# A change to a kernel

A Trainium2 kernel in raw Bass. Each change is traced through the code before it is run; then its result is given, and at the end why.

## The inputs

From the reference program:

~~~python
D_MODEL = 1024
BATCH = 1
SEQ = 512
DEPTH = 1
DEC_BATCH = 1
DEC_SEQ = 512
PAST_LEN = 128
GRID_W = 64
HEAD_DIM = 64
N_Q_HEADS = 8
N_KV_HEADS = 2
Q_GROUP = N_Q_HEADS // N_KV_HEADS
ATTN_W = N_Q_HEADS * HEAD_DIM
KV_W = N_KV_HEADS * HEAD_DIM
LRU_W = D_MODEL - ATTN_W
LRU_BLOCKS = 8
LRU_BLOCK_DIM = LRU_W // LRU_BLOCKS
CONV_W = 4
LRU_C = 8.0
N_EXPERTS = 16
EXPERT_CAPACITY_FACTOR = 2
D_EXPERT = D_MODEL
Q_BLOCK = 128
ROPE_THETA = 10000.0
EPS = 1e-6
IN_W = ATTN_W + 2 * KV_W + 2 * LRU_W
kernel_name = "hybrid_gqa_rglru_ec_moe_encoder"
_drawn_inputs = setup_inputs
def setup_inputs(seed: int = 0) -> dict:
    key = jax.random.key(seed)
    ks = jax.random.split(key, 20)
    f32 = jnp.float32
    nrm = lambda k, shape, s: jax.random.normal(k, shape, f32) * s
    u = jax.random.uniform(ks[12], (DEPTH, 2, LRU_W), f32, minval=0.9, maxval=0.999)
    a_base = u ** (1.0 / LRU_C)
    lam = jnp.log(a_base) - jnp.log1p(-a_base)
    return {
        "x_prompt": nrm(ks[0], (BATCH, SEQ, D_MODEL), 1.0),
        "x_sample": nrm(ks[1], (DEC_BATCH, DEC_SEQ, D_MODEL), 1.0),
        "norm1_g": 1.0 + nrm(ks[2], (DEPTH, D_MODEL), 0.02),
        "w_in": nrm(ks[3], (DEPTH, D_MODEL, IN_W), D_MODEL ** -0.5),
        "q_norm_g": 1.0 + nrm(ks[4], (DEPTH, HEAD_DIM), 0.02),
        "k_norm_g": 1.0 + nrm(ks[5], (DEPTH, HEAD_DIM), 0.02),
        "conv_w": nrm(ks[6], (DEPTH, CONV_W, LRU_W), CONV_W ** -0.5),
        "conv_b": nrm(ks[7], (DEPTH, LRU_W), 0.02),
        "lru_w_r": nrm(ks[8], (DEPTH, 2, LRU_BLOCKS, LRU_BLOCK_DIM, LRU_BLOCK_DIM), LRU_BLOCK_DIM ** -0.5),
        "lru_b_r": nrm(ks[9], (DEPTH, 2, LRU_W), 0.02),
        "lru_w_i": nrm(ks[10], (DEPTH, 2, LRU_BLOCKS, LRU_BLOCK_DIM, LRU_BLOCK_DIM), LRU_BLOCK_DIM ** -0.5),
        "lru_b_i": nrm(ks[11], (DEPTH, 2, LRU_W), 0.02),
        "lru_lambda": lam,
        "w_out": nrm(ks[13], (DEPTH, D_MODEL, D_MODEL), D_MODEL ** -0.5),
        "norm2_g": 1.0 + nrm(ks[14], (DEPTH, D_MODEL), 0.02),
        "router_w": nrm(ks[15], (DEPTH, D_MODEL, N_EXPERTS), D_MODEL ** -0.5),
        "exp_w_gate": nrm(ks[16], (DEPTH, N_EXPERTS, D_MODEL, D_EXPERT), D_MODEL ** -0.5),
        "exp_w_up": nrm(ks[17], (DEPTH, N_EXPERTS, D_MODEL, D_EXPERT), D_MODEL ** -0.5),
        "exp_w_down": nrm(ks[18], (DEPTH, N_EXPERTS, D_EXPERT, D_MODEL), D_EXPERT ** -0.5),
    }
def setup_inputs(seed=0):
    import zlib
    import numpy as np
    out = dict(_drawn_inputs(seed))
    spreads = {}
    factors = {'norm1_g': 3.412,
     'q_norm_g': 8.0,
     'k_norm_g': 8.0,
     'lru_b_r': 8.0,
     'lru_b_i': 7.82,
     'norm2_g': 3.828}
    for name, (base, spread) in spreads.items():
        noise = np.random.default_rng([zlib.crc32(name.encode()), seed]).standard_normal(out[name].shape)
        drawn = base * np.exp(spread * noise) if base else spread * noise
        out[name] = __import__('jax').numpy.asarray(drawn.astype(out[name].dtype))
    for name, factor in factors.items():
        out[name] = (out[name] * factor).astype(out[name].dtype)
    return out
~~~

## The kernel

This version passes the check below. Parts that the changes do not touch are left out, as marked.

~~~python
from contextlib import ExitStack
import concourse.bass as bass
from concourse import mybir
F32 = mybir.dt.float32
F32R = mybir.dt.float32r
U32 = mybir.dt.uint32
ALU = mybir.AluOpType
ACT = mybir.ActivationFunctionType
AX_X = mybir.AxisListType.X
P = 128
SEQS = 2
GRID_W = 64
ROPE_THETA = 10000.0
EPS = 1e-6
LRU_C = 8.0
CONV_LEFT = 2
def layer_program(nc, x0, x1, norm1_g, w_in, q_norm_g, k_norm_g, conv_w, conv_b, lru_w_r, lru_b_r,
                  lru_w_i, lru_b_i, lru_lambda, w_out, norm2_g, router_w, w_gate, w_up, w_down,
                  rope_cos, rope_sin, y):
    S, D = x0.shape[1], x0.shape[2]
    T = SEQS * S
    NB = T // P
    BPS = S // P
    KC = D // P
    HD = q_norm_g.shape[1]
    LRU_W = lru_lambda.shape[2]
    CT = LRU_W // P
    ATTN_W = D - LRU_W
    HQ = ATTN_W // HD
    KV_W = (w_in.shape[2] - ATTN_W - 2 * LRU_W) // 2
    QKV = ATTN_W + 2 * KV_W
    TAPS = conv_w.shape[1]
    BD = lru_w_r.shape[3]
    KVH = KV_W // HD
    E = router_w.shape[2]
    CAP = 2 * S // E
    assert SEQS * CAP == P and HD * 2 == P
    h2_rows = nc.dram_tensor("h2_rows", (T, D), F32, kind="Internal").ap()
    GW = 256
    XR0, GATE0 = QKV, QKV + LRU_W
    GROUPS = [("xr", 0, XR0), ("q", 0, 0), ("xr", 2, XR0 + GW), ("q", 1, GW), ("kv", 0, 2 * GW),
              ("gate", 0, GATE0), ("gate", 2, GATE0 + GW)]
    KV_G = 4
    NG = len(GROUPS)
    GATE_G = NG - 2
    JOBS = 4
    ctx = ExitStack()
    sem = lambda name: ctx.enter_context(nc.semaphore(name))
    base = -(-nc.sbuf_base // 64) * 64
    K = 1024
    def at(name, offset, shape, dt):
        return nc.alloc_sbuf_tensor_at(name, shape, dt, offset=base + offset)
# ... lines 53 to 56 left out
    SM = 2560
# ... lines 58 to 63 left out
    V_CONVW, V_CONVB, V_BR, V_BI, V_LAM = 0, 16, 20, 28, 36
    lru_out = at("lru_out", SM, [P, CT, T], F32)
    q_nat = at("q_nat", SM + 16 * K, [P, 2, NB, GW], F32)
# ... lines 67 to 69 left out
    hT_hi = at("hT_hi", R1, [P, KC, T], F32R)
    hT_lo = at("hT_lo", R1 + 32 * K, [P, KC, T], F32R)
# ... lines 72 to 74 left out
    XP = S + TAPS - 1
    xr_pad = at("xr_pad", R1 + 104 * K, [P, 2, SEQS, XP], F32)
    R2 = R1 + 104 * K + 8256
    assert 2 * SEQS * XP * 4 <= 8256
# ... lines 79 to 86 left out
    mult = [at(f"mult{d}", R3 + (16 + 16 * d) * K, [P, T], F32) for d in range(2)]
    def ib_of(ct, d):
        return (ib, mult)[ct % 2][d]
    def mult_of(ct, d):
        return (mult, ib)[ct % 2][d]
    xc_hi = at("xc_hi", SM + 12 * K, [P, T], F32R)
    xc_lo = [at(f"xc_lo{ct}", SM + 8 * K if ct < CT - 1 else R1 + 104 * K, [P, T], F32R) for ct in range(CT)]
    x_nat = at("x_nat", R3, [P, NB, D], F32)
    g1b = at("g1b", SM, [P, D], F32)
# ... lines 96 to 101 left out
    VW = (2 * KVH + 1) * HD
    v_hi = at("v_hi", R1 + 80 * K, [P, NB, VW], F32R)
    v_lo = at("v_lo", R1 + 90 * K, [P, NB, VW], F32R)
    QK = ATTN_W + KV_W
    NH = HQ + KVH
    cos_sin = at("cos_sin", SM + 8 * K, [P, 2, BPS, HD], F32)
    gains = at("gains", SM + 10 * K, [P, 2, HD], F32)
    tab = at("tab", R2 + 6 * K, [P, 4, BPS, HD], F32)
    turned = at("turned", R2 + 10 * K, [P, 2 * GW], F32)
    R4 = R3 + 36 * K
    qk_sq = [at(f"qk_sq{i}", o, [P, 2 * GW], F32) for i, o in enumerate((R4, R2 + 12 * K))]
    qk_stat = at("qk_stat", R4 + 2 * K, [P, 4, NB * NH], F32)
    assert R2 + 14 * K <= R3 and R4 + 2 * K + 16 * NB * NH <= nc.sbuf_usable_end - base
    PROB_SLOTS = 10
# ... lines 116 to 124 left out
    QUIET = R1 + 48 * K
# ... lines 126 to 131 left out
    aff_stat = at("aff_stat", R5 + 512 + 768, [P, 3, NB], F32)
    mixL_hi = at("mixL_hi", R1 + 32 * K, [P, CT, T], F32R)
    mixL_lo = at("mixL_lo", SM, [P, CT, T], F32R)
    wo_at = [SM + 16 * K + 8 * K * k for k in range(3)] + [R1 + 102 * K + 8 * K * k for k in range(3)] + [
        R1 + 64 * K + 8 * K * k for k in range(2)]
# ... lines 137 to 153 left out
    SPLIT = 6
# ... lines 155 to 167 left out
    bank = nc.alloc_psum_tensor("bank", [P, 8, 512], F32)
# ... lines 169 to 177 left out
    proj_done = sem("proj_done")
    xr_out, gate_out, q_out, kv_out = sem("xr_out"), sem("gate_out"), sem("q_out"), sem("kv_out")
    vec_t, vec_copied = sem("vec_t"), sem("vec_copied")
    dve_step, sp_exp_done, lru_c_done = sem("dve_step"), sem("sp_exp_done"), sem("lru_c_done")
    bd_loaded, bd_hi_done, bd_lo_done = sem("bd_loaded"), sem("bd_hi_done"), sem("bd_lo_done")
    xc_done, xc_hi_done, xc_lo_done = sem("xc_done"), sem("xc_hi_done"), sem("xc_lo_done")
    gates_done, sigm_done, gated = sem("gates_done"), sem("sigm_done"), sem("gated")
    exps_done, tanh_done, mult2_done, root_done, scan_done = (
        sem("exps_done"), sem("tanh_done"), sem("mult2_done"), sem("root_done"), sem("scan_done"))
# ... lines 187 to 207 left out
    aff_shifted, aff_exp_done, aff_done, affT_done = sem("aff_shifted"), sem("aff_exp_done"), sem("aff_done"), sem("affT_done")
    stacked_done, stackedT_done, routed = sem("stacked_done"), sem("stackedT_done"), sem("routed")
    pad_zeroed = sem("pad_zeroed")
    gate_loaded = [sem(f"gate_loaded{i}") for i in range(4)]
    down_loaded = [sem(f"down_loaded{i}") for i in range(4)]
    up_loaded = [sem(f"up_loaded{i}") for i in range(4)]
    row_hi, row_lo, row_used = sem("row_hi"), sem("row_lo"), sem("row_used")
    idx_copied, xs_loaded, xsT_done, xsT_hi_done, xsT_lo_done = (
        sem("idx_copied"), [sem(f"xs_loaded{i}") for i in range(2)], sem("xsT_done"), sem("xsT_hi_done"), sem("xsT_lo_done"))
    silu_done, hid_done, hidT_done, hidT_hi_done, hidT_lo_done = (
        sem("silu_done"), sem("hid_done"), sem("hidT_done"), sem("hidT_hi_done"), sem("hidT_lo_done"))
    ys_done, scattered, ys_free = sem("ys_done"), sem("scattered"), sem("ys_free")
    gather_ready, scatter_ready = sem("gather_ready"), sem("scatter_ready")
    SEMS_OF = {"xr": xr_out, "gate": gated, "q": q_out, "kv": kv_out}
    BY_CHANNEL = (0, 2, 1, 3)
    ORDER = [(g, BY_CHANNEL[j] if GROUPS[g][0] == "xr" and g else j) for g in range(NG) for j in range(JOBS)]
    FIRST_OF = {g: next(n for n, job in enumerate(ORDER) if job[0] == g) for g in range(NG)}
    LAST_OF = {g: max(n for n, job in enumerate(ORDER) if job[0] == g) for g in range(NG)}
    def evacuated(n):
        kind = GROUPS[ORDER[n][0]][0]
        return SEMS_OF[kind], sum(GROUPS[g][0] == kind for g, _ in ORDER[:n + 1])
    HALF = S // 2
    steps = [("square_x", 0), ("norm_x", 0), ("square_x", 1), ("norm_x", 1), ("turn_x", 0), ("turn_x", 1),
             ("w_hi", 0, 0), ("w_lo", 0, 0), ("hi_x", 0), ("lo_x", 0), ("w_hi", 0, 1), ("w_lo", 0, 1)]
    for b in range(2, NB + 1):
        if b < NB:
            steps += [("square_x", b), ("norm_x", b)]
        steps += [("hi_x", b - 1), ("lo_x", b - 1)]
        if b < NB:
            steps.append(("turn_x", b))
        if b == 3:
            steps.append(("vectors",))
        if b == 6:
            steps += [("w_hi", 1), ("w_lo", 1)]
        steps.append(("project_pair", b - 2))
        if b == 6:
            steps += [("empty", 0), ("empty", 1)]
    steps += [("project_pair", NB - 1), ("empty", 2), ("conv", 0)]
    LRU_AT = {}
    LRU_FROM = (5, 9, 13, 17)
    def lru_at(n, *steps_in):
        LRU_AT.setdefault(n, []).extend(steps_in)
    UNITS_Q, UNITS_QK = 2 * JOBS, 2 * JOBS + SEQS
# ... lines 251 to 253 left out
    for ct, c in enumerate(LRU_FROM):
        lru_at(c + 1, ("gates", ct, 0))
        lru_at(c + 2, ("gates", ct, 1))
        lru_at(c + 3, ("decay", ct))
        if ct < CT - 1:
            lru_at([8, 12, 16][ct], ("conv", ct + 1))
        lru_at(c + 4, ("scan", ct))
    PREPARE = ("square", "sum", "rstd", "rotate", "norm", "hi", "lo")
    for u, n in enumerate((14, 14, 17, 18, 19, 20), 4):
        lru_at(n, ("square", u), ("sum", u), *([("rotate", u)] if u < UNITS_QK - 1 else []))
    NORM_ORDER = (0, 1, 4, 5, 8, 2, 3, 6, 7, 9)
    BATCHES = ((0, JOBS), (JOBS, UNITS_QK))
    for batch, n in enumerate((13, 21)):
        lru_at(n, ("rstd", batch))
    for u, n in zip(NORM_ORDER, (21, 21, 21, 21, 21, 24, 24, 25, 25)):
        lru_at(n, ("norm", u))
    for b, n in enumerate((22, 22, 23, 23)):
        lru_at(n, ("hi", b), ("lo", b))
    lru_at(26, *[(stage, n) for stage in ("transpose", "out") for n in range(BPS)])
    for n in range(NG * JOBS):
        g, j = ORDER[n]
        if n >= JOBS:
            steps.append(("project", n))
        first = [step for step in LRU_AT.get(n, []) if step[0] in ("scan",)]
        steps += first
        if n >= JOBS:
            steps.append(("empty", n - 1))
        for w in range(2, NG):
            if n == FIRST_OF[w] - 3:
                steps += [("w_hi", w), ("w_lo", w)]
        steps += [step for step in LRU_AT.pop(n, []) if step not in first]
    steps.append(("empty", NG * JOBS - 1))
    assert not LRU_AT
    HEADS = SEQS * HQ
    UNITS = HEADS * BPS
    T_LAG, V_LAG = 6, 8
    USES = 3
    TURNS = [(b, i) for i in (2, 0, 1) for b in range(BPS)] + [(b, i) for b in range(BPS, NB) for i in (2, 0, 1)]
    EARLY = USES * BPS
    attn = [("transpose", BPS + n) for n in range(BPS)] + [("out", BPS + n) for n in range(BPS)] + [("exp_table", 0)]
    beside = {2: [('v', 0)], 3: [('rotate', 9)], 4: [('norm', 9)], 6: [('hi', 4)], 7: [('lo', 4)], 10: [('hi', 5)], 11: [('lo', 5)], 15: [('hi', 6)], 16: [('lo', 6)], 22: [('hi', 7)], 23: [('lo', 7)]}
    for n in range(2 * BPS, USES * NB):
        at_slot = n - 2 * BPS + 1 if n < EARLY else 10 + (n - EARLY) * 5 // 3
        beside.setdefault(at_slot, []).append(("transpose", n))
        beside.setdefault(at_slot + 1, []).append(("out", n))
    WO_EARLY = 6
    SPLIT_FROM = UNITS // 2 + 2
    for n in range(2 * (WO_EARLY + CT)):
        at_slot = SPLIT_FROM + ((7 * n + 1) // 3 if n < 2 * WO_EARLY else 3 * (n - 2 * WO_EARLY) + 1)
        beside.setdefault(at_slot, []).append(("split_hi", n))
        beside.setdefault(at_slot + 2, []).append(("split_lo", n))
    for u in range(UNITS + V_LAG + 2):
        attn.append(("slot", u))
        attn += beside.get(u, [])
        k = u - (UNITS + 2)
        if 0 <= k < WO_EARLY:
            attn.append(("project_out", k))
    def pair_set(b):
        return b if b < BPS else BPS + b % 2
    def turn_bank(n):
        return 4 + n % BPS if n < EARLY else 7
    def turn_out(n):
        return (qkT_out_a, qkT_out_v)[n % 2], n // 2 + 1
    def turn_to(n):
        b, i = TURNS[n]
        s, tok = b // BPS, slice((b % BPS) * P, (b % BPS + 1) * P)
        return qT[:, s, 4 * i:4 * i + 4, tok] if i < 2 else kT[:, s, :, :, tok].rearrange("p g v t -> p (g v) t")
    def last_turn(b):
        return max(n for n, turn in enumerate(TURNS) if turn[0] == b)
    def unit_ready(u):
        last = (2 * (u // JOBS) + 1, u % JOBS) if u < UNITS_Q else (KV_G, 2 * (u - UNITS_Q) + 1)
        return evacuated(ORDER.index(last))
    def unit(u):
        if u < UNITS_Q:
            return q_nat[:, u // JOBS, 2 * (u % JOBS):2 * (u % JOBS) + 2, :].rearrange("p b c -> p (b c)")
        return kv_nat[:, 0, BPS * (u - UNITS_Q):BPS * (u - UNITS_Q + 1), :].rearrange("p b c -> p (b c)")
    def batch_cols(n):
        return slice(8 * BATCHES[n][0], 8 * BATCHES[n][1])
    def q_heads(b):
        return q_nat[:, :, b, :].rearrange("p g (h d) -> p g h d", d=HD)
    def k_heads(b):
        return kv_nat[:, 0, b, :].rearrange("p (h d) -> p h d", d=HD)
    def units_before(b):
        return 5 if b < BPS else UNITS_QK
    PAIRS_ONE_BANK = 3
    def out_bank(pair):
        return 6 if pair < PAIRS_ONE_BANK or pair % 2 == 0 else 7
    def pair_cols(head):
        kv = head % HQ // (HQ // KVH)
        first = 2 * HD * kv + (HD if head % 2 == 0 else 0)
        return slice(first, first + 2 * HD)
    def v_of(v):
        return v[:, :, HD:HD + 2 * HD * KVH].rearrange("p b (g w) -> p b g w", g=KVH)[:, :, :, 0:HD]
    def v_in(v):
        return v[:, 1, :, :].rearrange("p b (g w) -> p b g w", g=KVH)
    block = ctx.enter_context(nc.Block())
    @block.sync
    def _(sp):
# ... lines 352 to 354 left out
        def load_bd(ct):
            for d in range(2):
                for m, w in enumerate((lru_w_r, lru_w_i)):
                    for n in range(P // BD):
                        sp.dma_start(bd_raw[n * BD:(n + 1) * BD, 2 * d + m, n * BD:(n + 1) * BD],
                                      w[0, d, ct * (P // BD) + n, :, :]).then_inc(bd_loaded, 16)
        def load_w(g):
            col = GROUPS[g][2]
            sp.dma_start(w_raw[:, :, :], w_in[0, :, col:col + GW].rearrange("(k p) n -> p k n", p=P)).then_inc(wraw_loaded, 16)
        def load_tables():
            sp.dma_start(cos_sin[:, 0, :, :], rope_cos.rearrange("(b p) d -> p b d", p=P)).then_inc(tabs_loaded, 16)
            sp.dma_start(cos_sin[:, 1, :, :], rope_sin.rearrange("(b p) d -> p b d", p=P)).then_inc(tabs_loaded, 16)
            for i, g in enumerate((q_norm_g, k_norm_g)):
                sp.dma_start(gains[:, i, :], g[0:1, :].to_broadcast([P, HD])).then_inc(tabs_loaded, 16)
        def load_x(b):
            src = (x0 if b < BPS else x1)[0, (b % BPS) * P:(b % BPS + 1) * P, :]
            sp.dma_start(x_nat[:, b, :], src).then_inc(x_loaded[b], 16)
        load_x(0)
        sp.dma_start(g1b[:, :], norm1_g[0:1, :].to_broadcast([P, D])).then_inc(g1_loaded, 16)
        load_x(1)
        first = w_in[0, :, GROUPS[0][2]:GROUPS[0][2] + GW].rearrange("(k p) n -> p k n", p=P)
        for part in range(2):
            ks = slice(part * KC // 2, (part + 1) * KC // 2)
            sp.dma_start(w_raw[:, ks, :], first[:, ks, :]).then_inc(w0_loaded[part], 16)
        for b in range(2, BPS):
            load_x(b)
        sp.dma_start(w1_raw[:, :, :], w_in[0, :, GROUPS[1][2]:GROUPS[1][2] + GW].rearrange("(k p) n -> p k n", p=P)).then_inc(w1_loaded, 16)
        for at_row, rows_in in rows:
            sp.dma_start(vec_rows[at_row:at_row + rows_in.shape[0], :], rows_in).then_inc(vec_loaded, 16)
# ... lines 384 to 387 left out
        load_bd(0)
        for g in range(2, NG):
            if g == 2:
                sp.wait_ge(w0_lo_done, 2)
            else:
                sp.wait_ge(wlo_done, g - 1)
            load_w(g)
            if 1 <= g - 1 < CT:
                sp.wait_ge(bd_lo_done, g - 1)
                load_bd(g - 1)
        def load_wo(k):
            sp.dma_start(wo_raw[k][:, :], w_out[0, k * P:(k + 1) * P, :]).then_inc(wo_loaded[k], 16)
# ... lines 400 to 412 left out
        def load(raw, i, w, e, loaded):
            sp.dma_start(raw[:, i, :, :], w[0, e, 2 * i * P:2 * (i + 1) * P, :].rearrange("(r p) n -> p r n", p=P)
                         if isinstance(e, int) else
                         w[0, bass.ds(e, 1), 2 * i * P:2 * (i + 1) * P, :].rearrange("o (r p) n -> p (o r) n", p=P)).then_inc(loaded[i], 16)
# ... lines 417 to 464 left out
    def _(pool):
        pool.memset(ident[:, :], 0.0).then_inc(ident_zeroed, 1)
        pool.memset(eps, EPS).then_inc(pool_ready, 1)
        pool.memset(bd_raw[:, :, :], 0.0).then_inc(pool_ready, 1)
        pool.memset(xr_pad[:, :, :, 0:CONV_LEFT], 0.0).then_inc(pool_ready, 1)
        pool.memset(xr_pad[:, :, :, CONV_LEFT + S:XP], 0.0).then_inc(pool_ready, 1)
        pool.wait_ge(ident_zeroed, 1)
        pool.affine_select(out=ident[:, :], in_=ident[:, :], compare_op=ALU.not_equal, fill=1.0, base=0,
# ... lines 473 to 479 left out
        pool.tensor_scalar(tab[:, 0:2, :, :], tab[:, 0:2, :, :], HD ** -0.5, 1.0, ALU.mult, ALU.mult).then_inc(tabs_done, 1)
        pool.wait_ge(proj_done, NG * JOBS)
        for v in (v_hi, v_lo):
            pool.memset(v[:, :, :].bitcast(F32).rearrange("p b (g d) -> p b g d", d=HD)[:, :, 0::2, :], 0.0).then_inc(v_zeroed, 1)
# ... lines 484 to 515 left out
        def scatter_step(e, copied):
            pool.tensor_copy(idx_now[:, 2:3], idx_all[:, bass.ds(e, 1)] if not isinstance(e, int) else idx_all[:, e:e + 1]).then_inc(idx_copied, 1)
            pool.wait_ge(idx_copied, copied)
            pool.wait_ge(ys_done, e + 2)
            pool.sem_inc(scatter_ready, 1)
            pool.indirect_dma_start(y, bass.IndirectOffsetOnAxis(ap=idx_now[:, 2:3], axis=0), ys[:, :], None, compute_op=ALU.add).then_inc(scattered, 16)
            pool.wait_ge(scattered, e * 16 + 16)
            pool.sem_inc(ys_free, 1)
# ... lines 524 to 537 left out
    def _(act):
        def prepare(kind, n=0):
# ... lines 540 to 548 left out
            elif kind == "hi":
                act.wait_ge(qk_norm_done, units_before(n))
                if n >= BPS:
                    act.wait_ge(rotated, UNITS_QK)
                    act.wait_ge(gates_done, 2 * CT)
                if n >= BPS + 2:
                    act.wait_ge(qkT_done, last_turn(n - 2) + 1)
                act.activation(q_pair[pair_set(n)][:, :, 0, :].rearrange("p (g h) d -> p g h d", g=2).bitcast(F32R), q_heads(n), ACT.Copy)
                act.activation(k_pair[pair_set(n)][:, :, 0, :, :].bitcast(F32R), k_heads(n).unsqueeze(2).to_broadcast([P, KVH, 2, HD]),
                               ACT.Copy).then_inc(qk_hi_done, 1)
        def turn_act(n):
            if n % 2 == 0:
                act.wait_ge(qkT_done, n + 1)
                if n < BPS:
                    act.wait_ge(wlo_done, NG - 1)
                act.activation(turn_to(n), bank[:, turn_bank(n), :].rearrange("p (h t) -> p h t", h=4), ACT.Copy).then_inc(qkT_out_a, 1)
        act.wait_ge(pool_ready, 1)
        act.activation(small[:, 122:123], eps, ACT.Sqrt)
        for step in steps:
# ... lines 568 to 574 left out
            elif kind == "hi_x":
                b, = arg
                for h in range(2):
                    act.wait_ge(xt_done, 2 * b + h + 1)
                    act.activation(hT_hi[:, 4 * h:4 * h + 4, b * P:(b + 1) * P],
                                   bank[:, 4 + 2 * (b % 2) + h, :].rearrange("p (k t) -> p k t", k=4), ACT.Copy).then_inc(ht_hi_done, 1)
            elif kind == "w_hi" and len(arg) == 2:
                part = arg[1]
                ks = slice(part * KC // 2, (part + 1) * KC // 2)
                act.wait_ge(w0_loaded[part], 16)
                act.activation(w_hi[:, 0, ks, :], w_raw[:, ks, :], ACT.Copy).then_inc(w0_hi_done, 1)
            elif kind == "w_hi":
                g, = arg
                if g == 1:
                    act.wait_ge(w1_loaded, 16)
                else:
                    act.wait_ge(wraw_loaded, 16 * (g - 1))
                if g >= 2:
                    act.wait_ge(proj_done, LAST_OF[g - 2] + 1)
                act.activation(w_hi[:, g % 2, :, :], (w1_raw if g == 1 else w_raw)[:, :, :], ACT.Copy).then_inc(whi_done, 1)
            elif kind == "softplus":
                act.wait_ge(sp_abs_done, 1)
                act.activation(sp_exp, sp_abs, ACT.Exp, scale=-1.0).then_inc(sp_exp_done, 1)
            elif kind == "empty":
                nth, = arg
                g, j = ORDER[nth]
                what, c0, _ = GROUPS[g]
                act.wait_ge(proj_done, nth + 1)
                if what == "gate":
                    act.activation(bank[:, nth % 4, :], bank[:, nth % 4, :], ACT.Gelu_apprx_tanh).then_inc(gate_out, 1)
                elif what == "xr":
                    if c0:
                        act.wait_ge(xc_done, c0 + j % 2 - 1)
                    act.activation(xr_pad[:, j % 2, j // 2, CONV_LEFT:CONV_LEFT + S], bank[:, nth % 4, :], ACT.Copy).then_inc(xr_out, 1)
                elif what == "q":
                    act.activation(q_nat[:, c0, 2 * j:2 * j + 2, :], bank[:, nth % 4, :].rearrange("p (b n) -> p b n", b=2),
                                   ACT.Copy).then_inc(q_out, 1)
                else:
                    act.activation(kv_nat[:, :, 2 * j:2 * j + 2, :].rearrange("p s b c -> p b s c"),
                                   bank[:, nth % 4, :].rearrange("p (b s c) -> p b s c", b=2, s=2), ACT.Copy).then_inc(kv_out, 1)
            elif kind == "conv":
                ct, = arg
                act.wait_ge(bd_loaded, 8 * 16 * (ct + 1))
                if ct:
                    act.wait_ge(gates_done, 2 * ct)
                act.activation(bd_hi[:, :, :], bd_raw[:, :, :], ACT.Copy).then_inc(bd_hi_done, 1)
                act.wait_ge(xc_done, ct + 1)
                act.activation(xc_hi[:, :], xc[:, :], ACT.Copy).then_inc(xc_hi_done, 1)
            elif kind == "gates":
                ct, d = arg
                act.wait_ge(gates_done, 2 * ct + d + 1)
                if ct:
                    act.wait_ge(mult2_done, 2 * (ct - 1) + d + 1)
                act.activation(rt[d][:, :], bank[:, 4:6, :].rearrange("p a b -> p (a b)"), ACT.Sigmoid,
                               bias=vecs[:, V_BR + CT * d + ct:V_BR + CT * d + ct + 1]).then_inc(sigm_done, 1)
                if ct:
                    act.wait_ge(scaled, 2 * (ct - 1) + d + 1)
                act.activation(ib_of(ct, d)[:, :], bank[:, 6:8, :].rearrange("p a b -> p (a b)"), ACT.Sigmoid,
                               bias=vecs[:, V_BI + CT * d + ct:V_BI + CT * d + ct + 1]).then_inc(sigm_done, 1)
            elif kind == "decay":
                ct, = arg
                act.wait_ge(sigm_done, 4 * ct + 4)
                act.wait_ge(gates_done, 2 * ct + 2)
                act.wait_ge(lru_c_done, 1)
                if ct:
                    act.wait_ge(scan_done, ct)
                for d in range(2):
                    c = CT * d + ct
                    act.activation(decay[d][:, :], rt[d][:, :], ACT.Exp, scale=neg_c[:, c:c + 1])
                    act.activation(mult_of(ct, d)[:, :], rt[d][:, :], ACT.Exp, scale=neg_2c[:, c:c + 1]).then_inc(exps_done, 1)
# ... lines 645 to 655 left out
        def split_wo_hi(k, half):
            cols = slice(half * D // 2, (half + 1) * D // 2)
            act.wait_ge(wo_loaded[k], 16)
            act.activation(wo_hi[k][:, cols], wo_raw[k][:, cols], ACT.Copy).then_inc(wo_hi_done, 1)
        act.wait_ge(scan_done, CT)
        for kind, n in attn:
            if kind == "hi":
                prepare(kind, n)
            elif kind == "v":
                act.wait_ge(proj_done, NG * JOBS)
                act.activation(v_of(v_hi), v_in(kv_nat), ACT.Copy).then_inc(v_hi_done, 1)
            elif kind == "out":
                turn_act(n)
            elif kind == "exp_table":
                act.activation(small[:, 122:123], eps, ACT.Exp)
            elif kind == "split_hi":
                if n < 2 * WO_EARLY:
                    split_wo_hi(n // 2, n % 2)
                else:
                    i, cols = (n - 2 * WO_EARLY) // 2, slice(n % 2 * S, (n % 2 + 1) * S)
                    act.wait_ge(scores_done, BPS * HQ)
                    act.wait_ge(gated, SEQS * CT)
                    act.activation(mixL_hi[:, i, cols], lru_out[:, i, cols], ACT.Copy).then_inc(mixL_hi_done, 1)
            elif kind == "slot":
                u, t, v = n, n - T_LAG, n - V_LAG - 1
                if v >= 0 and v % (2 * BPS) == 2 * BPS - 1:
# ... lines 682 to 684 left out
                    act.activation(mixA_hi[:, head % HQ // 2, head // HQ * S:(head // HQ + 1) * S], bank[:, out_bank(pair), :],
                                   ACT.Copy).then_inc(mixA_hi_done, 1)
                if t == 0:
                    act.wait_ge(qkT_done, EARLY)
                if 0 <= t < UNITS:
                    act.wait_ge(probT_done, t + 1)
                    if t >= BPS:
                        act.wait_ge(pv_done, t - BPS + 1)
                    act.activation(probT_hi[:, t % BPS, :], bank[:, 2 + t % BPS, :], ACT.Copy).then_inc(probT_hi_done, 1)
                if u < UNITS:
                    if u == 4:
                        act.wait_ge(gated, SEQS * CT)
                    act.wait_ge(max_done, u + 1)
                    if u >= PROB_SLOTS:
# ... lines 699 to 704 left out
        for b in range(NB + 1):
# ... lines 706 to 715 left out
            if b:
                c = b - 1
                for h in range(2):
# ... lines 719 to 721 left out
                    act.activation(h2T[:, c % 2, 4 * h:4 * h + 4, :], bank[:, 4 + h, :].rearrange("p (k t) -> p k t", k=4),
                                   ACT.Copy).then_inc(h2T_out, 1)
        act.wait_ge(aff_shifted, 1)
        act.activation(aff_e[:, :, :], aff_e[:, :, :], ACT.Exp).then_inc(aff_exp_done, 1)
        def hi_row(first, m, raw, loaded, value, j, inc=1):
            row, back = first + (8 * m + j), 8 * m + j - (SPLIT - 1)
            act.wait_ge(loaded[j // 2], value)
            if isinstance(row, int) and 16 <= row < 19:
                act.wait_ge(row_used, row - 11)
            elif not isinstance(row, int) or row >= SPLIT:
                act.wait_ge(row_used, first + back if back >= 0 else first - -back)
            act.activation(e_hi[:, (8 * m + j) % SPLIT, :], raw[:, j // 2, j % 2, :], ACT.Copy).then_inc(row_hi, inc)
        def turn_hi(out, done, count, out_done):
            for h in range(2):
                act.wait_ge(done, count + (h + 1))
                act.activation(out[:, 4 * h:4 * h + 4, :], bank[:, 6 + h, :].rearrange("p (k t) -> p k t", k=4), ACT.Copy).then_inc(out_done, 1)
        def silu_of(e, used):
            act.wait_ge(row_used, used)
            act.activation(silu[:, :], bank[:, 0:2, :].rearrange("p a b -> p (a b)"), ACT.Silu).then_inc(silu_done, 1)
        def results(e):
            act.wait_ge(ys_free, e + 1)
            act.activation(ys[:, :], bank[:, 4:6, :].rearrange("p a b -> p (a b)"), ACT.Copy,
                           scale=gate_all[:, e:e + 1] if isinstance(e, int) else gate_all[:, bass.ds(e, 1)]).then_inc(ys_done, 1)
        def step_hi(e, parity):
            n = (e + 1) * 24
            for j in range(8):
                hi_row(n, 0, raw_gate, gate_loaded, (e + 2) * 16, j)
            turn_hi(hidT_hi, hidT_done, e * 2, hidT_hi_done)
            for j in range(8):
                hi_row(n, 1, raw_down, down_loaded, (e + 1) * 16, j)
                if j == 5:
                    act.wait_ge(hid_done, e + 1)
                    silu_of(e + 1, n + 8)
            return n
        act.sem_inc(ys_done, 1)
        act.wait_ge(outproj_done, NB)
# ... lines 758 to 767 left out
        def step_act(e, parity, more):
            n = step_hi(e, parity)
            if more:
                turn_hi(xsT_hi[:, parity, :, :], xsT_done, (e + 2) * 2, xsT_hi_done)
            for j in range(8):
                hi_row(n, 2, raw_up, up_loaded, (e + 2) * 16, j)
                if j == 5:
                    act.wait_ge(row_used, n + 16)
                    results(e)
# ... lines 777 to 783 left out
        turn_hi(hidT_hi, hidT_done, 2 * (E - 1), hidT_hi_done)
        for j in range(2, 8):
            hi_row(24 * E, 0, raw_down, down_loaded, 16 * E, j)
        act.wait_ge(row_used, 24 * E + 8)
        results(E - 1)
    @block.tensor
    def _(pe):
        def product(out, l_hi, l_lo, r_hi, r_lo, first, last):
            pe.matmul(out, l_hi, r_hi, start=first, stop=False)
            pe.matmul(out, l_hi, r_lo, start=False, stop=False)
            return pe.matmul(out, l_lo, r_hi, start=False, stop=last)
        def transposes(out_bank, pieces, done):
            for i, piece in enumerate(pieces):
                ins = pe.transpose(bank[:, out_bank, i * P:(i + 1) * P], piece, ident[:, :])
            ins.then_inc(done, 1)
        def turn_heads(n):
            b, i = TURNS[n]
            pe.wait_ge(qk_lo_done, b + 1)
            if n < BPS:
                pe.wait_ge(sigm_done, 4 * CT)
            elif n < EARLY:
                pe.wait_ge(*turn_out(n - BPS))
            else:
                pe.wait_ge(*turn_out(n - 1))
            if i < 2:
                pieces = [q_pair[pair_set(b)][:, 4 * i + h, :, :].rearrange("p a d -> p (a d)") for h in range(4)]
            else:
                pieces = [k_pair[pair_set(b)][:, g, v, :, :].rearrange("p a d -> p (a d)") for g in range(KVH) for v in range(2)]
            transposes(turn_bank(n), pieces, qkT_done)
        pe.wait_ge(pool_ready, 5)
        for step in steps:
            kind, arg = step[0], step[1:]
            if kind == "turn_x":
                b, = arg
                pe.wait_ge(xn_ready, b + 1)
                if b >= 2:
                    pe.wait_ge(ht_lo_done, 2 * (b - 1))
                for h in range(2):
# ... lines 822 to 825 left out
            elif kind == "project_pair":
                t, c = divmod(arg[0], 2)
                pe.wait_ge(ht_lo_done, BPS * (t + 1))
                src, tok, ch = slice(2 * t * P, 2 * (t + 1) * P), slice(t % 2 * 2 * P, (t % 2 + 1) * 2 * P), slice(c * P, (c + 1) * P)
                for k in range(KC):
                    if t == 0 and c == 0 and k % 4 == 0:
                        pe.wait_ge(w0_lo_done, k // 4 + 1)
                    ins = product(bank[:, t // 2 * 2 + c, tok], w_hi[:, 0, k, ch], w_lo[:, 0, k, ch], hT_hi[:, k, src], hT_lo[:, k, src],
                                  k == 0, k == KC - 1)
                if t % 2:
                    ins.then_inc(proj_done, 1)
            elif kind == "vectors":
                pe.wait_ge(vec_loaded, 5 * 16)
                pe.transpose(bank[:, 3, 0:44], vec_rows[:, :], ident[0:44, 0:44]).then_inc(vec_t, 1)
                pe.wait_ge(vec_copied, 1)
            elif kind == "project":
                n, = arg
                g, j = ORDER[n]
                what, c0, _ = GROUPS[g]
                if n == FIRST_OF[g]:
                    pe.wait_ge(wlo_done, g)
                if n >= 4:
                    pe.wait_ge(*evacuated(n - 4))
                wh, wl = w_hi[:, g % 2, :, :], w_lo[:, g % 2, :, :]
                if what in ("q", "kv"):
                    for i in range(2):
                        tok = slice((2 * j + i) * P, (2 * j + i + 1) * P)
                        for k in range(KC):
                            ins = product(bank[:, n % 4, i * GW:(i + 1) * GW], hT_hi[:, k, tok], hT_lo[:, k, tok],
                                          wh[:, k, :], wl[:, k, :], k == 0, k == KC - 1)
                else:
                    ch = slice((j % 2) * P, (j % 2 + 1) * P)
                    tok = slice((j // 2) * S, (j // 2 + 1) * S)
                    for k in range(KC):
                        ins = product(bank[:, n % 4, :], wh[:, k, ch], wl[:, k, ch], hT_hi[:, k, tok], hT_lo[:, k, tok],
                                      k == 0, k == KC - 1)
                ins.then_inc(proj_done, 1)
            elif kind == "gates":
                ct, d = arg
                pe.wait_ge(bd_lo_done, ct + 1)
                pe.wait_ge(xc_lo_done, ct + 1)
                if ct or d:
                    pe.wait_ge(sigm_done, 4 * ct + 2 * d)
                for m in range(2):
                    for s in range(SEQS):
                        tok = slice(s * S, (s + 1) * S)
                        ins = product(bank[:, 4 + 2 * m + s, :], bd_hi[:, 2 * d + m, :], bd_lo[:, 2 * d + m, :],
                                      xc_hi[:, tok], xc_lo[ct][:, tok], True, True)
                ins.then_inc(gates_done, 1)
            elif kind == "transpose":
                turn_heads(*arg)
        def project_out(b, k):
            tok = slice(b * P, (b + 1) * P)
            if b == 0:
                if k < WO_EARLY:
# ... lines 881 to 888 left out
            for h in range(2):
                cols = slice(h * 512, (h + 1) * 512)
                ins = product(bank[:, 2 * (b % 2) + h, :], hi[:, i, tok], lo[:, i, tok], wo_hi[k][:, cols], wo_lo[k][:, cols],
                              k == 0, k == KC - 1)
            return ins
        for kind, n in attn:
            if kind == "transpose":
# ... lines 896 to 899 left out
            elif kind == "slot":
# ... lines 901 to 924 left out
                if 0 <= v < UNITS:
# ... lines 926 to 932 left out
                    blk, cols = BPS * s + kc, pair_cols(head)
                    product(bank[:, out_bank(pair), :], v_hi[:, blk, cols], v_lo[:, blk, cols], probT_hi[:, kc, :], probT_lo[:, kc, :],
                            head % 2 == 0 and kc == 0, head % 2 == 1 and kc == BPS - 1).then_inc(pv_done, 1)
        for b in range(NB + 2):
# ... lines 937 to 968 left out
        def rows(first, m, first_bank, l_hi, l_lo, between, inc_last=1):
            for j in range(8):
                if j in between:
                    between[j]()
                pe.wait_ge(row_lo, first + (8 * m + j + 1))
                slot = (8 * m + j) % SPLIT
                for h in range(2):
                    cols = slice(h * 512, (h + 1) * 512)
                    ins = product(bank[:, first_bank + h, :], l_hi[:, j, :], l_lo[:, j, :], e_hi[:, slot, cols], e_lo[:, slot, cols],
                                  j == 0, j == 7)
                ins.then_inc(row_used, inc_last if j == 7 else 1)
        def turn_tokens(loaded, parity):
            pe.wait_ge(xs_loaded[parity], loaded)
            for h in range(2):
                transposes(6 + h, [xs[:, parity, (4 * h + i) * P:(4 * h + i + 1) * P] for i in range(4)], xsT_done)
        def turn_hidden(e):
            pe.wait_ge(hid_done, e + 1)
            for h in range(2):
                transposes(6 + h, [hid[:, (4 * h + i) * P:(4 * h + i + 1) * P] for i in range(4)], hidT_done)
# ... lines 988 to 990 left out
        def tokens_1():
            turn_tokens(16, 1)
# ... lines 993 to 997 left out
            def hidden():
                pe.wait_ge(xsT_lo_done, e * 2 + 4)
                turn_hidden(e)
            def tokens():
                turn_tokens(tokens_at(e, parity), parity)
# ... lines 1003 to 1009 left out
        def tokens_at(e, parity):
            return (e - parity) * 8 + 32
        with pe.Fori(0, (E - 2) // 2) as pair:
            e = pair * 2
# ... lines 1014 to 1021 left out
    def _(dve):
        own = [0]
        def link(ins):
            own[0] += 1
            ins.then_inc(dve_step, 1)
            dve.wait_ge(dve_step, own[0])
        def newton(rstd, mean_sq, tmp):
            link(dve.tensor_tensor(tmp, rstd, rstd, ALU.mult))
            link(dve.tensor_tensor(tmp, tmp, mean_sq, ALU.mult))
            link(dve.tensor_scalar(tmp, tmp, -0.5, 1.5, ALU.mult, ALU.add))
            return dve.tensor_tensor(rstd, rstd, tmp, ALU.mult)
        def prepare(kind, n=0):
            if kind == "sum":
# ... lines 1035 to 1063 left out
            elif kind == "norm":
                dve.wait_ge(rotated, n + 1)
                dve.wait_ge(qk_rstd_done, 1 + (n >= JOBS))
                heads = unit(n).rearrange("p (h d) -> p h d", d=HD)
                dve.tensor_tensor(heads, heads, qk_stat[:, 3, 8 * n:8 * n + 8].unsqueeze(2).to_broadcast([P, 8, HD]),
# ... lines 1069 to 1076 left out
        def turn_dve(n):
            if n % 2:
                dve.wait_ge(qkT_done, n + 1)
                if n < BPS:
                    dve.wait_ge(wlo_done, NG - 1)
                dve.tensor_copy(turn_to(n), bank[:, turn_bank(n), :].rearrange("p (h t) -> p h t", h=4)).then_inc(qkT_out_v, 1)
        dve.wait_ge(g1_loaded, 16)
        for step in steps:
# ... lines 1085 to 1094 left out
            elif kind == "lo_x":
                b, = arg
                for h in range(2):
                    dve.wait_ge(ht_hi_done, 2 * b + h + 1)
                    out = hT_lo[:, 4 * h:4 * h + 4, b * P:(b + 1) * P]
                    dve.tensor_tensor(out, bank[:, 4 + 2 * (b % 2) + h, :].rearrange("p (k t) -> p k t", k=4),
                                      hT_hi[:, 4 * h:4 * h + 4, b * P:(b + 1) * P].bitcast(F32),
                                      ALU.subtract).then_inc(ht_lo_done, 1)
            elif kind == "w_lo" and len(arg) == 2:
# ... lines 1104 to 1116 left out
            elif kind == "softplus":
                lam = vecs[:, V_LAM:V_LAM + 2 * CT]
                link(dve.tensor_scalar(sp_neg, lam, -1.0, None, ALU.mult))
                dve.tensor_tensor(sp_abs, lam, sp_neg, ALU.max).then_inc(sp_abs_done, 1)
# ... lines 1121 to 1125 left out
                link(dve.tensor_tensor(sp_z2, sp_z, sp_z, ALU.mult))
                link(dve.tensor_scalar(sp_p, sp_z2, 1.0 / 17, None, ALU.mult))
                for n in range(15, 1, -2):
                    link(dve.scalar_tensor_tensor(out=sp_p, in0=sp_p, scalar=1.0 / n, in1=sp_z2, op0=ALU.add, op1=ALU.mult))
                link(dve.scalar_tensor_tensor(out=sp_p, in0=sp_p, scalar=1.0, in1=sp_z, op0=ALU.add, op1=ALU.mult))
                link(dve.scalar_tensor_tensor(out=sp_p, in0=sp_p, scalar=2.0, in1=sp_pos, op0=ALU.mult, op1=ALU.add))
                dve.tensor_scalar(lru_c, sp_p, LRU_C, None, ALU.mult)
                dve.tensor_scalar(neg_c, sp_p, -LRU_C, None, ALU.mult)
                dve.tensor_scalar(neg_2c, sp_p, -2 * LRU_C, None, ALU.mult).then_inc(lru_c_done, 1)
            elif kind == "empty":
                n, = arg
                g, j = ORDER[n]
                what, c0, _ = GROUPS[g]
                if what == "gate":
                    i = JOBS * (g - GATE_G) + j
                    dve.wait_ge(scan_done, c0 + j % 2 + 1)
                    dve.wait_ge(gate_out, i + 1)
                    out = lru_out[:, c0 + j % 2, (j // 2) * S:(j // 2 + 1) * S]
                    dve.tensor_tensor(out, out, bank[:, n % 4, :], ALU.mult).then_inc(gated, 1)
            elif kind == "conv":
                ct, = arg
                xcs = xc[:, :].rearrange("p (s t) -> p s t", s=SEQS)
                taps = [xr_pad[:, ct % 2, :, i:i + S] for i in range(TAPS)]
                w = [vecs[:, V_CONVW + CT * i + ct:V_CONVW + CT * i + ct + 1] for i in range(TAPS)]
                dve.wait_ge(xr_out, (3, 4, 6, 8)[ct])
                link(dve.tensor_scalar(xcs, taps[0], w[0], vecs[:, V_CONVB + ct:V_CONVB + ct + 1], ALU.mult, ALU.add))
                for i in range(1, TAPS):
                    ins = dve.scalar_tensor_tensor(out=xcs, in0=taps[i], scalar=w[i], in1=xcs, op0=ALU.mult, op1=ALU.add)
                    if i < TAPS - 1:
                        link(ins)
                ins.then_inc(xc_done, 1)
                dve.wait_ge(bd_hi_done, ct + 1)
                dve.tensor_tensor(bd_lo[:, :, :], bd_raw[:, :, :], bd_hi[:, :, :].bitcast(F32), ALU.subtract).then_inc(bd_lo_done, 1)
                if ct == 0:
                    dve.wait_ge(tabs_done, 5)
                dve.wait_ge(xc_hi_done, ct + 1)
                dve.tensor_tensor(xc_lo[ct][:, :], xc[:, :], xc_hi[:, :].bitcast(F32), ALU.subtract).then_inc(xc_lo_done, 1)
            elif kind == "decay":
                ct, = arg
                for d in range(2):
                    dve.wait_ge(sigm_done, 4 * ct + 2 * d + 2)
                    link(dve.tensor_tensor(ib_of(ct, d)[:, :], ib_of(ct, d)[:, :], xc[:, :], ALU.mult))
            elif kind == "scan":
# ... lines 1169 to 1188 left out
            elif kind == "out":
                turn_dve(*arg)
        dve.wait_ge(proj_done, NG * JOBS)
        def split_wo_lo(k, half):
            cols = slice(half * D // 2, (half + 1) * D // 2)
            dve.wait_ge(wo_hi_done, 2 * k + half + 1)
            dve.tensor_tensor(wo_lo[k][:, cols], wo_raw[k][:, cols], wo_hi[k][:, cols].bitcast(F32), ALU.subtract).then_inc(wo_lo_done, 1)
# ... lines 1196 to 1272 left out
        def lo_row(first, m, raw, j, inc=1):
            slot = (8 * m + j) % SPLIT
            dve.wait_ge(row_hi, first + (8 * m + j + 1))
            dve.tensor_tensor(e_lo[:, slot, :], raw[:, j // 2, j % 2, :], e_hi[:, slot, :].bitcast(F32), ALU.subtract).then_inc(row_lo, inc)
        def turn_lo(out, hi, hi_done, count, done):
            for h in range(2):
                dve.wait_ge(hi_done, count + (h + 1))
                dve.tensor_tensor(out[:, 4 * h:4 * h + 4, :], bank[:, 6 + h, :].rearrange("p (k t) -> p k t", k=4),
                                  hi[:, 4 * h:4 * h + 4, :].bitcast(F32), ALU.subtract).then_inc(done, 1)
        def hidden(e):
            dve.wait_ge(row_used, e * 24 + 24)
            dve.wait_ge(silu_done, e + 1)
            dve.tensor_tensor(hid[:, :], bank[:, 2:4, :].rearrange("p a b -> p (a b)"), silu[:, :], ALU.mult).then_inc(hid_done, 1)
# ... lines 1286 to 1317 left out
_INS = ["x_prompt", "x_sample", "norm1_g", "w_in", "q_norm_g", "k_norm_g", "conv_w", "conv_b", "lru_w_r", "lru_b_r",
        "lru_w_i", "lru_b_i", "lru_lambda", "w_out", "norm2_g", "router_w", "exp_w_gate", "exp_w_up", "exp_w_down"]
def rope_tables(S, head_dim):
    import numpy as np
    pos = np.arange(S)
    axis_dim = head_dim // 2
    inv_freq = (np.float32(ROPE_THETA) ** (-np.arange(0, axis_dim, 2, dtype=np.float32) / np.float32(axis_dim))).astype(np.float32)
    row = (pos // GRID_W).astype(np.float32)[:, None] * inv_freq
    col = (pos % GRID_W).astype(np.float32)[:, None] * inv_freq
    cos = np.concatenate([np.cos(row), np.cos(row), np.cos(col), np.cos(col)], axis=1).astype(np.float32)
    sin = np.concatenate([np.sin(row), -np.sin(row), np.sin(col), -np.sin(col)], axis=1).astype(np.float32)
    return cos, sin
def kernel(**inputs):
# ... lines 1331 to 1335 left out
    S, D = inputs["x_prompt"].shape[1:]
    cos, sin = rope_tables(S, inputs["q_norm_g"].shape[1])
    given = {name: np.ascontiguousarray(inputs[name]) for name in _INS} | {"rope_cos": cos, "rope_sin": sin}
    for name, a in given.items():
        arrays[f"in_{name}_dram"] = a
        args.append(nc.dram_tensor(f"in_{name}_dram", a.shape, mybir.dt.from_np(a.dtype), kind="ExternalInput").ap())
    args.append(nc.dram_tensor("y_dram", (SEQS * S, D), F32, kind="ExternalOutput").ap())
# ... lines 1343 to 1346 left out
~~~

## The check

Each version is built for the chip and then run in the instruction-level simulator with its race detector on. The run must end, and the outputs must be finite and agree with the reference within bounds. A version can fail by a data race, a semaphore race, a deadlock, NaN or inf, wrong values, a read of memory that it has not written, or a refusal by the build. The simulator fills memory that was never written with NaN and refuses most reads of bytes that still belong to an earlier tile. The race detector takes semaphore waits and drains, with what follows from them, as order. Queue order serves between TensorE's matmuls and transposes, except in the row-tile case below; on another engine it does not order a compute instruction's write after an earlier compute instruction's read, whatever the distance. It also counts as data races, when nothing orders them, two engines on one PSUM bank and 32-partition quadrant, reads included; two matmuls from different row tiles of one tiling mode into one bank and quadrant; and two Pool instructions in which different Q7 cores both read or both write the same 16 partitions, the cores being counted from each operand's start partition. A wait on an engine's compute instruction covers its earlier compute instructions. Most reads of SBUF or PSUM bytes last written under another tensor's name are refused, padding included.

## Change 1, to the kernel above

~~~diff
--- before.py
+++ after.py
@@ -223,6 +223,8 @@
     ORDER = [(g, BY_CHANNEL[j] if GROUPS[g][0] == "xr" and g else j) for g in range(NG) for j in range(JOBS)]
     FIRST_OF = {g: next(n for n, job in enumerate(ORDER) if job[0] == g) for g in range(NG)}
     LAST_OF = {g: max(n for n, job in enumerate(ORDER) if job[0] == g) for g in range(NG)}
+    def job_bank(n):
+        return n % 4 if n < NG * JOBS - 4 else 4 + n % 4
     def evacuated(n):
         kind = GROUPS[ORDER[n][0]][0]
         return SEMS_OF[kind], sum(GROUPS[g][0] == kind for g, _ in ORDER[:n + 1])
@@ -279,7 +281,7 @@
         if n >= JOBS:
             steps.append(("empty", n - 1))
         for w in range(2, NG):
-            if n == FIRST_OF[w] - 3:
+            if n == FIRST_OF[w] - (0, 0, 3, 3, 3, 3, 4)[w]:
                 steps += [("w_hi", w), ("w_lo", w)]
         steps += [step for step in LRU_AT.pop(n, []) if step not in first]
     steps.append(("empty", NG * JOBS - 1))
@@ -311,7 +313,7 @@
     def pair_set(b):
         return b if b < BPS else BPS + b % 2
     def turn_bank(n):
-        return 4 + n % BPS if n < EARLY else 7
+        return n if n < BPS else 4 + n % BPS if n < EARLY else 7
     def turn_out(n):
         return (qkT_out_a, qkT_out_v)[n % 2], n // 2 + 1
     def turn_to(n):
@@ -601,17 +603,17 @@
                 what, c0, _ = GROUPS[g]
                 act.wait_ge(proj_done, nth + 1)
                 if what == "gate":
-                    act.activation(bank[:, nth % 4, :], bank[:, nth % 4, :], ACT.Gelu_apprx_tanh).then_inc(gate_out, 1)
+                    act.activation(bank[:, job_bank(nth), :], bank[:, job_bank(nth), :], ACT.Gelu_apprx_tanh).then_inc(gate_out, 1)
                 elif what == "xr":
                     if c0:
                         act.wait_ge(xc_done, c0 + j % 2 - 1)
-                    act.activation(xr_pad[:, j % 2, j // 2, CONV_LEFT:CONV_LEFT + S], bank[:, nth % 4, :], ACT.Copy).then_inc(xr_out, 1)
+                    act.activation(xr_pad[:, j % 2, j // 2, CONV_LEFT:CONV_LEFT + S], bank[:, job_bank(nth), :], ACT.Copy).then_inc(xr_out, 1)
                 elif what == "q":
-                    act.activation(q_nat[:, c0, 2 * j:2 * j + 2, :], bank[:, nth % 4, :].rearrange("p (b n) -> p b n", b=2),
+                    act.activation(q_nat[:, c0, 2 * j:2 * j + 2, :], bank[:, job_bank(nth), :].rearrange("p (b n) -> p b n", b=2),
                                    ACT.Copy).then_inc(q_out, 1)
                 else:
                     act.activation(kv_nat[:, :, 2 * j:2 * j + 2, :].rearrange("p s b c -> p b s c"),
-                                   bank[:, nth % 4, :].rearrange("p (b s c) -> p b s c", b=2, s=2), ACT.Copy).then_inc(kv_out, 1)
+                                   bank[:, job_bank(nth), :].rearrange("p (b s c) -> p b s c", b=2, s=2), ACT.Copy).then_inc(kv_out, 1)
             elif kind == "conv":
                 ct, = arg
                 act.wait_ge(bd_loaded, 8 * 16 * (ct + 1))
@@ -799,8 +801,8 @@
         def turn_heads(n):
             b, i = TURNS[n]
             pe.wait_ge(qk_lo_done, b + 1)
-            if n < BPS:
-                pe.wait_ge(sigm_done, 4 * CT)
+            if n < 2 * BPS:
+                pe.wait_ge(gated, n + 1)
             elif n < EARLY:
                 pe.wait_ge(*turn_out(n - BPS))
             else:
@@ -844,20 +846,22 @@
                 what, c0, _ = GROUPS[g]
                 if n == FIRST_OF[g]:
                     pe.wait_ge(wlo_done, g)
-                if n >= 4:
+                if n >= NG * JOBS - 4:
+                    pe.wait_ge(sigm_done, 4 * CT)
+                else:
                     pe.wait_ge(*evacuated(n - 4))
                 wh, wl = w_hi[:, g % 2, :, :], w_lo[:, g % 2, :, :]
                 if what in ("q", "kv"):
                     for i in range(2):
                         tok = slice((2 * j + i) * P, (2 * j + i + 1) * P)
                         for k in range(KC):
-                            ins = product(bank[:, n % 4, i * GW:(i + 1) * GW], hT_hi[:, k, tok], hT_lo[:, k, tok],
+                            ins = product(bank[:, job_bank(n), i * GW:(i + 1) * GW], hT_hi[:, k, tok], hT_lo[:, k, tok],
                                           wh[:, k, :], wl[:, k, :], k == 0, k == KC - 1)
                 else:
                     ch = slice((j % 2) * P, (j % 2 + 1) * P)
                     tok = slice((j // 2) * S, (j // 2 + 1) * S)
                     for k in range(KC):
-                        ins = product(bank[:, n % 4, :], wh[:, k, ch], wl[:, k, ch], hT_hi[:, k, tok], hT_lo[:, k, tok],
+                        ins = product(bank[:, job_bank(n), :], wh[:, k, ch], wl[:, k, ch], hT_hi[:, k, tok], hT_lo[:, k, tok],
                                       k == 0, k == KC - 1)
                 ins.then_inc(proj_done, 1)
             elif kind == "gates":
@@ -1141,7 +1145,7 @@
                     dve.wait_ge(scan_done, c0 + j % 2 + 1)
                     dve.wait_ge(gate_out, i + 1)
                     out = lru_out[:, c0 + j % 2, (j // 2) * S:(j // 2 + 1) * S]
-                    dve.tensor_tensor(out, out, bank[:, n % 4, :], ALU.mult).then_inc(gated, 1)
+                    dve.tensor_tensor(out, out, bank[:, job_bank(n), :], ALU.mult).then_inc(gated, 1)
             elif kind == "conv":
                 ct, = arg
                 xcs = xc[:, :].rearrange("p (s t) -> p s t", s=SEQS)
~~~

### Trace

1. The hunks in order.
- `job_bank(n)`: `n % 4` for n < 24, `4 + n % 4` for jobs 24..27 (NG = 7, JOBS = 4). These are PSUM banks 4..7.
- Weight split: the offsets `(0, 0, 3, 3, 3, 3, 4)[w]` move `w_hi`/`w_lo` of group 6 from step 21 to step 20.
- `turn_bank`: turns 0..3 go to banks 0..3; turns 4..11 stay in 4..7; later ones stay in 7.
- ACT `empty`: the four kinds read (gate also writes) `job_bank(nth)`.
- `turn_heads`: turns 0..7 wait `gated >= n + 1`. Before, turns 0..3 waited `sigm_done`, and turns 4..7 waited `turn_out(n - 4)`.
- PE `project`: jobs 24..27 wait `sigm_done >= 16`, the rest `evacuated(n - 4)`; outputs go to `job_bank(n)`.
- DVE `empty`: the gate product reads `job_bank(n)`.

2. Do all users of a job's bank agree? Jobs 0..3 are written by `project_pair` at `t // 2 * 2 + c`, banks 0..3, and `job_bank` gives 0..3. Job 12 is bank 0 on PE and ACT. Jobs 24, 25, 26, 27 are banks 4, 5, 6, 7 on PE, in the Gelu and in the DVE product. `project` steps exist only for `n >= JOBS`, so `evacuated(n - 4)` never gets a negative index. The banks agree.

3. Are banks 4..7 free when job 24 starts? Their LRU users are PE `gates` (banks 4..7) and the ACT Sigmoids on `bank[:, 4:6]` and `bank[:, 6:8]`, each adding 1 to `sigm_done`: 2 per (ct, d), 16 in all. `LRU_FROM[3] = 17` puts ("gates", 3, 0) at step 18 and ("gates", 3, 1) at 19. PE issued those matmuls before project 24, and `sigm_done >= 16` means the last reader of bank 7 completed. `turn_x` in banks 4..7 is long past: its reader `lo_x` signals `ht_lo_done`, which `project_pair` needs. Turns 0..3, which once took these banks at step 26, have left. Each accumulation begins with `k == 0`, so old written-bits do no harm.

4. Can `sigm_done >= 16` block for ever? ACT reaches both Sigmoid steps at 18 and 19. They need `gates_done` 7 and 8 from PE, issued before project 24, and `mult2_done` and `scaled` up to 6, from ct = 2. The ct = 2 scan is at step 17. None of these needs job 24, so there is no cycle.

5. Jobs 20..23 stay in banks 0..3 and wait `evacuated(16..19)`, the kv copies. Job 24 no longer waits for job 20's product, and it does not write bank 0, so that removal costs no bank safety.

6. Turns 0..3 now write banks 0..3. The previous users are jobs 20..23: PE write, ACT Gelu in place, DVE product. For group 5, `i = JOBS * (g - GATE_G) + j` is 0..3, and job 20 + i sits in bank i. Turn n waits `gated >= n + 1`, the product of job 20 + n. That product itself waited `gate_out >= i + 1`, so the Gelu is ordered too. Turn 0 needs gated 1, turn 3 needs gated 4. Both pair with the right bank.

7. Can those waits deadlock? Products 20..23 are at DVE steps 21..24, and turns 0..3 are at PE step 26. Product 23 needs `scan_done >= 2` and `proj_done` 24 through the Gelu, both earlier. DVE first waits for `qkT_done` in its step 26 `out`, after products 20..25. Product 24 needs `scan_done >= 3`, and `("scan", 2)` is at 17. It closes.

8. Turns 4..7, banks 4..7: job 24 + i has gated value 5 + i, and turn 4 + i waits `gated >= 5 + i`. Turn 7 waits 8, which DVE posts in `("empty", 27)`, before its attention part. ACT's Gelu 27 likewise comes before its attention loop. Turns 8..11 wait `turn_out(n - 4)` and share the bank of turns 4..7: for turn 8, `turn_out(4)` is `qkT_out_a >= 3`. Turn 12 goes to bank 7 and waits `turn_out(11)`, its last reader. These fit.

9. What went with the removed waits `turn_out(0..3)` before turns 4..7? They told PE that kT blocks 0..3 were written. The first score slot uses all four, and its waits are left out, so it may have leaned on them. Turns 1 and 3 are DVE copies at step 26. DVE issues the products of jobs 26 and 27 after them, so `gated >= 8` at turn 7 covers both copies, since a wait on an engine's compute instruction covers its earlier compute instructions. Turns 0 and 2 are ACT copies at step 26. The Gelu of job 27 follows them on ACT, and DVE waited for it by `gate_out >= 8` before posting gated 8. So after turn 7, PE is behind all four copies, whatever slot 0 waits for.

10. The same ordering protects the scores and the probability transposes that may reuse banks 0..3. ACT's reads of banks 0 and 2 and DVE's reads of 1 and 3 all precede gated 8. The transposes of probabilities into banks 4 and 5 (`2 + t % BPS`) follow turns 8 and 9 as before; their waits are left out, and the turns' banks and places there are unchanged.

11. Do two engines meet in one bank near step 26? PE writes banks 0..3 by turns, while Gelu and product of 24 and 25 are in banks 4 and 5, and projects 26 and 27 in 6 and 7. ACT reads turn 0 only after `qkT_done >= 1`; DVE reads turn 1 after `qkT_done >= 2`. The PSUM page of the Trainium skill makes bank × quadrant the unit of collision. Every pair sharing a bank is ordered by `sigm_done`, `proj_done`, `gate_out`, `gated` or `qkT_done`.

12. Earlier split of group 6: it writes `w_hi[:, 0]`, last read by group 4, jobs 16..19. ACT waits `proj_done >= LAST_OF[4] + 1 = 20`, which PE posts with project 19. The load is the fifth on `wraw_loaded`, `16 * 5 = 80`, and SP issues it after `wlo_done >= 5`, which is `w_lo` 5 at step 17. Project 24 waits `wlo_done >= 6`. DVE's body for `w_lo` is left out, but its input `w_hi` 6 already implies proj_done 20. At step 20 nothing needed by the split comes later in any stream: PE posts 20 before it, and ACT has just done `("empty", 19)`, which needs the same value.

13. Is kT written too early now? ACT's turn 0 follows `gated >= 1`, and product 20 comes on DVE after `("scan", 3)`, since scans are put first in step 21. So the LRU work on scan temporaries is over. The copy also still waits `wlo_done >= 6`, satisfied at step 20, with `w_raw` no longer needed. The addresses of kT are left out.

14. Operands: PE writes PSUM, and ACT and DVE read it with one PSUM tensor input, in fp32, each product within one bank. No SBUF allocation or semaphore is added. The semaphores of the changed waits keep their single incrementing engines.

15. Weighing: no fault was found. The riskiest new access is PE's reuse of banks 0..3, and beside it its first read of kT now that turns 4..7 no longer wait `turn_out(0..3)`. It is closed by `pe.wait_ge(gated, n + 1)` at n = 0..3 for the banks and at n = 7 for the copies. Remaining doubt lies in the left-out overlays and slot waits. The forecast is that the version passes.

Verdict before the run: it passes the check (chance of passing: 92 in 100).

### Result

The version passed the check. It also gave the right result on a Trainium2 chip.

## Why change 1 passed

A near version failed with a data race:

~~~text
PsumBankConflict: PSUM bank conflict (core 0): Activation READ(bank) and the earlier DVE READ(bank) both use PSUM bank 1, partitions 0-31, and nothing orders them: the earlier instruction is DVE instruction #185 and engine Activation is only synchronized with DVE instructions through #184.
Prior Instruction I-6468 : DVE TensorTensor wait:S[gate_out]>=2 out=[dt.float32@lru_out_53_set+1024:[[4096, 128], [1, 512]]] in=[dt.float32@lru_out_53_set+1024:[[4096, 128], [1, 512]], dt.float32@bank_set+512:[[4096, 128], [1, 512]]] op=AluOpType.mult  update:S[gated]++1
[cut]
~~~

From that version to this one:

~~~diff
--- before.py
+++ after.py
@@ -604,15 +604,15 @@
                 act.wait_ge(proj_done, nth + 1)
                 if what == "gate":
-                    act.activation(bank[:, nth % 4, :], bank[:, nth % 4, :], ACT.Gelu_apprx_tanh).then_inc(gate_out, 1)
+                    act.activation(bank[:, job_bank(nth), :], bank[:, job_bank(nth), :], ACT.Gelu_apprx_tanh).then_inc(gate_out, 1)
                 elif what == "xr":
                     if c0:
                         act.wait_ge(xc_done, c0 + j % 2 - 1)
-                    act.activation(xr_pad[:, j % 2, j // 2, CONV_LEFT:CONV_LEFT + S], bank[:, nth % 4, :], ACT.Copy).then_inc(xr_out, 1)
+                    act.activation(xr_pad[:, j % 2, j // 2, CONV_LEFT:CONV_LEFT + S], bank[:, job_bank(nth), :], ACT.Copy).then_inc(xr_out, 1)
                 elif what == "q":
-                    act.activation(q_nat[:, c0, 2 * j:2 * j + 2, :], bank[:, nth % 4, :].rearrange("p (b n) -> p b n", b=2),
+                    act.activation(q_nat[:, c0, 2 * j:2 * j + 2, :], bank[:, job_bank(nth), :].rearrange("p (b n) -> p b n", b=2),
                                    ACT.Copy).then_inc(q_out, 1)
                 else:
                     act.activation(kv_nat[:, :, 2 * j:2 * j + 2, :].rearrange("p s b c -> p b s c"),
-                                   bank[:, nth % 4, :].rearrange("p (b s c) -> p b s c", b=2, s=2), ACT.Copy).then_inc(kv_out, 1)
+                                   bank[:, job_bank(nth), :].rearrange("p (b s c) -> p b s c", b=2, s=2), ACT.Copy).then_inc(kv_out, 1)
             elif kind == "conv":
                 ct, = arg
@@ -1146,5 +1146,5 @@
                     dve.wait_ge(gate_out, i + 1)
                     out = lru_out[:, c0 + j % 2, (j // 2) * S:(j // 2 + 1) * S]
-                    dve.tensor_tensor(out, out, bank[:, n % 4, :], ALU.mult).then_inc(gated, 1)
+                    dve.tensor_tensor(out, out, bank[:, job_bank(n), :], ALU.mult).then_inc(gated, 1)
             elif kind == "conv":
                 ct, = arg
~~~

The easiest break was a split between writer and readers of the last four gate jobs. `pe.wait_ge(sigm_done, 4 * CT)` replaces `evacuated(n - 4)`, so project 25 no longer follows the product of job 21. That is safe only because job 25 leaves bank 1: `job_bank(25)` is 5 in the PE matmul, the Gelu and the DVE product. `sigm_done >= 16` covers the LRU's last reads of banks 4 to 7.

The near version kept `nth % 4` on ACT and `n % 4` on DVE. The message's prior instruction waits `gate_out>=2` and reads `bank_set+512`: it is the product of job 21 in bank 1. The later Activation read is likely Gelu 25 on `25 % 4` = 1. In the kernel before the change, `gated >= 2` before project 25, then `proj_done`, ordered it. The rule, one PSUM bank and quadrant not shared by two unordered engines, reads included, comes from the message and from the Trainium skill's PSUM page.

Turns 0 to 3 now enter banks 0 to 3. `pe.wait_ge(gated, n + 1)` pairs turn n with the product of job 20 + n, and `gated >= 8` at turn 7 also covers the four kT copies that `turn_out(0..3)` used to cover.

The trace in hindsight. The forecast was right. Step 2 compares the writer and the readers of each moved gate job, which is exactly what the near version got wrong. Steps 3, 6 and 9 close the dropped waits: 16 sigmoid signals, gated 1 to 4 for banks 0 to 3, gated 8 for the copies. Steps 10, 12 and 13 leaned partly on left-out lines: the slot waits, the `w_lo` body and the address of kT. The pass settles those doubts for the simulator, and the correct chip result agrees.

To carry over. When some jobs move to other PSUM banks and their reuse wait is replaced, check that the writer and every reader on every engine use the same bank function, and find for each old bank the wait that orders its next user after its last reader.
